# A change to a kernel

A Trainium2 kernel in raw Bass. Each change is traced through the code before it is run; then its result is given, and at the end why.

## The inputs

From the reference program:

~~~python
D_MODEL = 1024
BATCH = 1
SEQ = 512
DEPTH = 2
N_MIXERS = 2
N_A = (DEPTH + 1) // 2
N_B = DEPTH // 2
MLA_HEADS = 16
MLA_Q_RANK = 512
MLA_KV_RANK = 256
MLA_NOPE = 64
MLA_ROPE = 32
MLA_V = 64
MLA_IN = MLA_Q_RANK + MLA_KV_RANK + MLA_ROPE
DSA_HEADS = 16
DSA_KV_HEADS = 4
DSA_GROUP = DSA_HEADS // DSA_KV_HEADS
DSA_HEAD_DIM = 64
IDX_HEADS = 8
IDX_DIM = 64
TOPK_MAX = 256
DSA_IN = (DSA_HEADS * DSA_HEAD_DIM + 2 * DSA_KV_HEADS * DSA_HEAD_DIM
          + IDX_HEADS * IDX_DIM + IDX_DIM + IDX_HEADS)
MEM_LEN = 256
XA_HEADS = 4
XA_HEAD_DIM = D_MODEL // XA_HEADS
FFN_HIDDEN = -(-8 * D_MODEL // (3 * 256)) * 256
REL_BUCKETS = 32
REL_MAX_DIST = 128
Q_BLOCK = 128
ROPE_BASE = 10000.0
LN_EPS = 1e-5
RMS_EPS = 1e-6
ALPHA = (2 * DEPTH) ** 0.25
BETA = (8 * DEPTH) ** -0.25
gather_rows = jax.vmap(lambda table, idx: table[idx])
DEPTH_2 = 1
ATTN_W = D_MODEL // 2
N_ATTN_HEADS = 8
HEAD_DIM = ATTN_W // N_ATTN_HEADS
POOL_W = D_MODEL - ATTN_W
D_FF = 2816
CONV_W = 3
def setup_inputs(seed=0):
    out = dict(first_inputs(seed))
    for name, value in second_inputs(seed + 1).items():
        if name != "x":
            out[name + "_2"] = value
    return out
def setup_inputs(seed=0):
    import zlib
    import numpy as np
    out = dict(_drawn_inputs(seed))
    spreads = {}
    factors = {'mla_q_norm': 8.0,
     'mla_kv_norm': 8.0,
     'norm1_g_2': 8.0,
     'norm2_g_2': 8.0,
     'pool_scale_2': 3.237,
     'ffn_conv_b_2': 8.0,
     'final_g_2': 2.878}
    for name, (base, spread) in spreads.items():
        noise = np.random.default_rng([zlib.crc32(name.encode()), seed]).standard_normal(out[name].shape)
        drawn = base * np.exp(spread * noise) if base else spread * noise
        out[name] = __import__('jax').numpy.asarray(drawn.astype(out[name].dtype))
    for name, factor in factors.items():
        out[name] = (out[name] * factor).astype(out[name].dtype)
    return out
~~~

## The kernel

This version passes the check below. Parts that the changes do not touch are left out, as marked.

~~~python
from contextlib import ExitStack
import numpy as np
import concourse.bass as bass
from concourse import mybir
ALU = mybir.AluOpType
ACT = mybir.ActivationFunctionType
F32 = mybir.dt.float32
F32R = mybir.dt.float32r
BF16 = mybir.dt.bfloat16
I32 = mybir.dt.int32
P = 128
S, D, MEM = 512, 1024, 256
# ... lines 13 to 28 left out
UW = 2048
STAGES = [
# ... lines 31 to 36 left out
    ("fox_u", 2, 4), ("fox_f", 1, 1), ("fox_qk", 4, 8), ("fox_v", 2, 8), ("fox_pool", 1, 4), ("fox_o", 4, 8),
    ("ffn_in2", 22, 44), ("ffn_down2", 11, 0),
]
UNIT0, TILE0, UNITS, TILES = {}, {}, {}, {}
_u, _t = 0, 4
for _name, _nu, _nt in STAGES:
    UNIT0[_name], TILE0[_name], UNITS[_name], TILES[_name] = _u, _t, _nu, _nt
# ... lines 44 to 46 left out
LOADED = []
for _name, _nu, _ in STAGES:
    for _ in range(_nu):
        LOADED.append((LOADED[-2] if len(LOADED) > 1 else 0) + 16 * LOADS.get(_name, 2))
STEP0 = {"mla": 4, "xa0": 68, "dsa": 84, "xa1": 148, "fox": 164}
FILLS = ["x0", "mla_o", "ln0", "xa0_o", "dsa_o", "ln3", "xa1_o", "fox_o"]
# ... lines 53 to 115 left out
def build_program(nc, A, consts, out):
    ctx = ExitStack()
    with ctx:
# ... lines 119 to 132 left out
        RAW = keep("RAW", [P, 2, UW])
        WH = keep("WH", [P, 2, UW], F32R)
        WL = keep("WL", [P, 2, UW], F32R)
# ... lines 136 to 254 left out
        w_loaded = [sem("w_loaded0"), sem("w_loaded1")]
        slot_cleared = sem("slot_cleared")
        w_hi = sem("w_hi")
        w_split = sem("w_split")
        tile_ready = sem("tile_ready")
# ... lines 260 to 308 left out
        keys_padded = sem("keys_padded")
# ... lines 310 to 391 left out
        EVEN0 = {"mla_o": 1, "fox_o": 1 + HEADS // 2}
        W_HALF = [slice(0, UW // 2), slice(UW // 2, UW)]
        SHARED = {"ln1": UNIT0["xa_o0"] + 5, "ln2": UNIT0["ffn_down0"] + 12,
                  "ln4": UNIT0["xa_o1"] + 5, "ln5": UNIT0["ffn_down1"] + 12}
# ... lines 396 to 398 left out
        def f32(ap):
            return ap.bitcast(F32)
# ... lines 401 to 452 left out
        SOURCES = {
# ... lines 454 to 456 left out
            "fox_qk": wide(fox_w, 0), "fox_v": wide(fox_w, 1024), "fox_f": narrow(fox_w, 1536, P),
            "fox_u": wide(fox_w, 1544), "fox_pool": pool_w, "fox_o": wide(A["w_out_2"][0], 0),
# ... lines 459 to 467 left out
        def _(sp):
# ... lines 469 to 477 left out
            def load(name, i, j):
                u0 = UNIT0[name]
                slot = (u0 + j) % 2
                src = SOURCES[name] if name in SOURCES else None
                if not (isinstance(i, int) and u0 + i < 2):
                    sp.wait_ge(w_split, i + (u0 - 1))
                parts = src(i, RAW[:, slot, :])
                for dst, part in parts:
                    sp.dma_start(dst, part).then_inc(w_loaded[slot], 16)
# ... lines 487 to 567 left out
        def split_hi(act, u, par, wait):
            act.wait_ge(w_loaded[par], wait[2])
            if wait[0] is not None:
                act.wait_ge(wait[0], wait[1])
            nc.scalar.activation(WH[:, par, :], RAW[:, par, :], ACT.Copy).then_inc(w_hi, 1)
        def split_lo(dve, u, par):
            dve.wait_ge(w_hi, u + 1)
            nc.vector.tensor_tensor(WL[:, par, :], RAW[:, par, :], f32(WH[:, par, :]),
                                    ALU.subtract).then_inc(w_split, 1)
        def next_hi(act, name, i, j, used, count):
            u = UNIT0[name] + 2
            if isinstance(i, int) and u + i >= N_UNITS:
                return
            par = (UNIT0[name] + j) % 2
            loads = LOADED[u + i] if isinstance(i, int) else (i - j) * 16 + LOADED[u + j]
            split_hi(act, u + i, par, (used, count, loads))
        def next_lo(dve, name, i, j):
            u = UNIT0[name] + 2
            if isinstance(i, int) and u + i >= N_UNITS:
                return
            split_lo(dve, u + i, (UNIT0[name] + j) % 2)
        @block.tensor
        def _(pe):
# ... lines 591 to 609 left out
            def wcols(slot, n, k0, k1, nch=DC):
                return [(WH[:, slot, c * n + k0:c * n + k1], WL[:, slot, c * n + k0:c * n + k1]) for c in range(nch)]
            def xpairs(hi=XH, lo=XL, nch=DC, c0=0):
                return [(hi[:, c0 + c, :], lo[:, c0 + c, :]) for c in range(nch)]
            def wait_unit(name, i):
                pe.wait_ge(w_split, i + (UNIT0[name] + 1))
            def wide_stage(name, xs, fill=None, order=range(DC), behind=None, halves=False, amid=None):
                def first():
                    wait_unit(name, 0)
                    slot = UNIT0[name] % 2
# ... lines 620 to 629 left out
                def unit(i, j):
                    wait_unit(name, i)
                    slot = (UNIT0[name] + j) % 2
# ... lines 633 to 678 left out
            def in_halves(name, xs, fill, amid=None):
                t = TILE0[name]
                slots = [(UNIT0[name] + u) % 2 for u in range(2)]
# ... lines 682 to 800 left out
            slot = UNIT0["mla_in"] % 2
            wait_unit("mla_in", 0)
            for c in range(DC):
                pe.wait_ge(x_split, FILL0["x0"] + max(c, 1) + 1)
                for k in range(2):
                    w = slice(256 * c + P * k, 256 * c + P * k + P)
                    ops = [(a[:, slot, w], b[:, c, :]) for a, b in ((WH, XH), (WH, XL), (WL, XH))]
# ... lines 808 to 815 left out
            def down_tiles(i, first, n):
                wait_unit("mla_in", i)
                for k in range(n):
                    t = t0 + first + k
                    tile_start(t)
                    w = wcols((UNIT0["mla_in"] + i) % 2, P * n, P * k, P * k + P)
# ... lines 822 to 827 left out
            def up_keys_values(i):
                wait_unit("mla_ukv", i)
                slot = (UNIT0["mla_ukv"] + i) % 2
# ... lines 831 to 858 left out
            for i in range(4):
                wait_unit("mla_uq", i)
                slot = (UNIT0["mla_uq"] + i) % 2
# ... lines 862 to 893 left out
            def cross_attention(layer, stage):
# ... lines 895 to 897 left out
                def unit(first):
                    def one(i, j):
                        v = i + first
                        wait_unit(name, v)
                        slot = (UNIT0[name] + j) % 2
# ... lines 903 to 943 left out
            def down_stage(f):
                name = f"ffn_down{f}"
                def unit(i, j, first, last):
                    wait_unit(name, i)
                    pe.wait_ge(hid_split, i * 2 + (FC * f + 2))
                    slot = (UNIT0[name] + j) % 2
                    for n in (6, 7, 0, 1, 2, 3, 4, 5) if first else range(DC):
# ... lines 951 to 953 left out
                        for c in range(2):
                            x = i * 2 + c
                            w = [h[:, slot, D * c + P * n:D * c + P * n + P] for h in (WH, WL)]
# ... lines 957 to 984 left out
            slot = UNIT0["dsa_ki"] % 2
# ... lines 986 to 1008 left out
            for i in range(4):
                wait_unit("dsa_q", i)
                slot = (UNIT0["dsa_q"] + i) % 2
# ... lines 1012 to 1029 left out
            slot = UNIT0["dsa_k"] % 2
# ... lines 1031 to 1035 left out
            row_tiles(TILE0["dsa_v"], wcols(UNIT0["dsa_v"] % 2, 256, 0, 256), 256)
# ... lines 1037 to 1042 left out
            def bias_group(kb, kg2, par):
                n = NQ - kb
                done = sum(4 * (NQ - b) for b in range(kb))
                pe.wait_ge(bias_free, kg2 * 2 * n + (BIAS_CREDIT + done + (par - 1) * n))
                for k in range(8):
                    by_act = kb < 3 and k % 4 == 0
                    if by_act:
                        pe.wait_ge(steps_act, kg2 * 4 + (8 * kb + 2 * par + k // 4 + 1))
                    elif kb < 3:
                        pe.wait_ge(steps_dve, kg2 * 12 + (24 * kb + 6 * par + k - k // 4))
                    else:
                        pe.wait_ge(steps_dve, kg2 * 16 + (72 + 8 * par + k + 1))
                    for qb in range(kb, NQ):
                        for part in range(3):
                            mm = nc.tensor.matmul(bank[4 * par + qb][:, 64 * k:64 * k + 64],
# ... lines 1058 to 1060 left out
            for kb in range(NQ):
                with pe.Fori(0, 2) as kg2:
                    for par in range(2):
                        bias_group(kb, kg2, par)
# ... lines 1065 to 1078 left out
            pe.wait_ge(keys_padded, 2)
# ... lines 1080 to 1087 left out
            slot = UNIT0["fox_f"] % 2
# ... lines 1089 to 1092 left out
            for i in range(2):
                wait_unit("fox_v", i)
                row_tiles(TILE0["fox_v"] + 4 * i, wcols((UNIT0["fox_v"] + i) % 2, 256, 0, 256), 256)
            wait_unit("fox_pool", 0)
            slot = UNIT0["fox_pool"] % 2
            for g in range(4):
                t = TILE0["fox_pool"] + g
                tile_start(t)
                pe.wait_ge(pool_split, g + 1)
                three(bank[t % 4][:, :], [(WH[:, slot, P * g:P * g + P], WL[:, slot, P * g:P * g + P])],
                      [(PLH[:, g, :], PLL[:, g, :])]).then_inc(tile_ready, 1)
            pe.wait_ge(tile_free, TILE0["fox_o"])
            pe.wait_ge(gates_set, 4)
            pe.wait_ge(gates_in, 16 * 6)
            pe.wait_ge(keys_padded, 4)
# ... lines 1108 to 1114 left out
            attention("fox", 1, 8, fox_logits, head_av("fox", pair_of_heads(VF)), o_split("fox_o", FILL0["fox_o"] + 4),
                      not_staged)
            wide_stage("fox_o", xpairs(), "fox_o", (4, 5, 6, 7, 0, 1, 2, 3))
# ... lines 1118 to 1143 left out
        def _(act):
# ... lines 1145 to 1150 left out
            split_hi(act, 0, 0, (None, 0, LOADED[0]))
# ... lines 1152 to 1155 left out
            split_hi(act, 1, 1, (None, 0, LOADED[1]))
            def after_unit(name, i, j, tiles_through):
                next_hi(act, name, i, j, tile_ready, tiles_through)
            t0 = TILE0["mla_in"]
            def down_out(i, first, dsts):
# ... lines 1161 to 1163 left out
                after_unit("mla_in", i, i, t0 + first + len(dsts))
# ... lines 1165 to 1202 left out
            after_unit("mla_ukv", 0, 0, TILE0["mla_ukv"] + 8)
# ... lines 1204 to 1207 left out
            after_unit("mla_ukv", 1, 1, TILE0["mla_ukv"] + 16)
            for i in range(4):
# ... lines 1210 to 1214 left out
                after_unit("mla_uq", i, i, TILE0["mla_uq"] + 3 * i + 3)
# ... lines 1216 to 1255 left out
            def wide_units(name, per_unit, pairs=None):
                def unit(i, j):
                    per_unit(i, j)
                    after_unit(name, i, j, i * 2 + (TILE0[name] + 2))
# ... lines 1260 to 1262 left out
            def proj_and_memory(stage, layer):
                for i in range(4):
# ... lines 1265 to 1269 left out
                    after_unit(stage, i, i, TILE0[stage] + 2 * i + 2)
# ... lines 1271 to 1347 left out
            def cross_attention(layer, stage):
                proj_and_memory(stage, layer)
                name = f"xa_kv{layer}"
                def kv(first):
                    def unit(i, j):
# ... lines 1353 to 1361 left out
                        after_unit(name, v, j, v * 2 + (TILE0[name] + 2))
# ... lines 1363 to 1382 left out
                for i in range(4):
                    if i in (0, 3):
                        mod_load(MOD_N * layer + i // 3)
                    after_unit(f"xa_o{layer}", i, i, TILE0[f"xa_o{layer}"] + 2 * i + 2)
                half_ln(f"ln{3 * layer + 1}")
            def hidden(f):
                name = f"ffn_in{f}"
                def unit(i, j):
# ... lines 1391 to 1395 left out
                    if early:
                        after_unit(name, i, j, t + 2)
# ... lines 1398 to 1412 left out
                    if f < 2 and not early:
                        after_unit(name, i, j, t + 2)
                    act.wait_ge(tile_free, t + 2)
                    copy(HH[:, bass.ds(i, 1), :], HF[:, j, :]).then_inc(hid_hi, 1)
                    if f == 2 and not early:
                        after_unit(name, i, j, t + 2)
# ... lines 1419 to 1433 left out
            for i in range(2):
                after_unit("dsa_qi", i, i, TILE0["dsa_qi"] + 2 * i + 2)
# ... lines 1436 to 1447 left out
            after_unit("dsa_ki", 0, 0, t + 3)
            for i in range(4):
# ... lines 1450 to 1459 left out
                after_unit("dsa_q", i, i, TILE0["dsa_q"] + 2 * i + 2)
# ... lines 1461 to 1464 left out
            after_unit("dsa_k", 0, 0, TILE0["dsa_k"] + 2)
# ... lines 1466 to 1486 left out
            def bias_out(kb, kg2, par):
                act.wait_ge(step_used, kg2 * 16 + (32 * kb + 8 * par + 8 + 8))
                for qb in range(kb, NQ):
                    src = bank[4 * par + qb][:, :].rearrange("q (k h) -> q h k", h=HEADS)
                    k0 = kg2 * 64 + (32 * par + P * kb + BOFF[qb])
                    copy(BI[:, :, bass.ds(k0, 32)], src).then_inc(bias_free, 1)
            steps(0, 0, (0, 4))
            act.wait_ge(scores_moved, 1)
            for n in range(1, 12):
                steps(n // 4, n % 4, (0, 4))
                bias_out((n - 1) // 4, (n - 1) % 4 // 2, (n - 1) % 2)
            bias_out(2, 1, 1)
            with act.Fori(0, 2) as kg2:
                for par in range(2):
                    bias_out(3, kg2, par)
            def o_copy(g, hh):
                r = head_rows(hh)
                copy(QD[r, hh // 2, :], bank[6 + hh % 2][r, :]).then_inc(o_copied, 1)
            act.sem_inc(o_copied, 2)
            attention("dsa", 1, 16, None, o_copy)
            for c in range(DC):
                act.wait_ge(o_copied, 2 + HEADS)
                if c == 0:
                    act.wait_ge(av_done, STEP0["dsa"] + 64)
                copy(XH[:, c, :], QD[:, c, :]).then_inc(x_hi, 1)
            after_unit("dsa_v", 0, 0, TILE0["dsa_v"] + 4)
            cross_attention(1, "dsa_o")
            hidden(1)
            def rms(name, ready, var_bank, gain, offset, hi, before=None):
                norm(name, ready, var_bank, lambda c: gain[:, c:c + 1],
                     None if offset is None else (lambda c: offset[:, c:c + 1]), False, hi, XT, before=before)
            next_hi(act, "ffn_down1", 10, 10, y_ready, 2 * DC)
            for h in range(2):
                half_squared_by_act("ln5", h)
            half_deviation("ln5", 0)
            half_shift("ln5", 0)
            half_deviation("ln5", 1)
            half_shift("ln5", 1, range(2))
            half_deviation("rms1", 0)
            act.wait_ge(mod_out, 4)
            half_shift("rms1", 0)
            half_shift("ln5", 1, range(2, DC))
            half_deviation("rms1", 1)
            half_shift("rms1", 1)
            for i in range(2):
                after_unit("fox_u", i, i, TILE0["fox_u"] + 2 * i + 2)
                for k in range(2):
                    t = TILE0["fox_u"] + 2 * i + k
                    act.wait_ge(tile_ready, t + 1)
                    copy(UF[:, 2 * i + k, :], bank[t % 4][:, :]).then_inc(tile_free, 1)
            t = TILE0["fox_f"]
            act.wait_ge(tile_ready, t + 1)
            act.wait_ge(gate_in, 16)
            nc.scalar.activation(FG[:, 0, :], bank[t % 4][:, :], ACT.Identity, bias=BF[:, 0:1]).then_inc(tile_free, 1)
            act.wait_ge(tile_free, t + 1)
            nc.scalar.activation(FG[:, 1, :], FG[:, 0, :], ACT.Abs).then_inc(f_act, 1)
            act.wait_ge(f_act, 1)
            nc.scalar.activation(FG[:, 1, :], FG[:, 1, :], ACT.Exp, scale=-1.0).then_inc(f_act, 1)
            act.wait_ge(f_act, 2)
            nc.scalar.activation(FG[:, 1, :], FG[:, 1, :], ACT.Ln, bias=EPS[:, 2:3]).then_inc(f_act, 1)
            after_unit("fox_f", 0, 0, t + 1)
            for i in range(4):
                for k in range(2):
                    t = TILE0["fox_qk"] + 2 * i + k
                    act.wait_ge(tile_ready, t + 1)
                    if i < 2:
                        copy(QF[:, 2 * i + k, :], bank[t % 4][:, :]).then_inc(tile_free, 1)
                    else:
                        copy(QF[0:64, 2 * i + k, :], bank[t % 4][0:64, :])
                        copy(KO[64:128, 2 * i + k - 4, :], bank[t % 4][64:128, :]).then_inc(tile_free, 1)
                after_unit("fox_qk", i, i, TILE0["fox_qk"] + 2 * i + 2)
                act.wait_ge(pool_dve, POOL_DONE[i])
                copy(PLH[:, i, :], PW[:, 0, :]).then_inc(pool_hi, 1)
            for i in range(2):
                for k in range(NQ):
# ... lines 1562 to 1568 stand in the diff
                sc = COLS["pool_scale"] + g
                nc.scalar.activation(UF[:, g, :], bank[t % 4][:, :], ACT.Copy, scale=COL[:, sc:sc + 1]).then_inc(tile_free, 1)
# ... lines 1571 to 1577 stand in the diff
                nc.scalar.activation(SQ2[c // 4][:, c % 4, :], XT[:, c, :], ACT.Square).then_inc(gate_squared, 1)
            for i in range(4):
                gate_square(2 * i)
                if i < 3:
                    after_unit("fox_o", i, i, TILE0["fox_o"] + 2 * i + 2)
                    gate_square(2 * i + 1)
            for h in range(2):
                if h == 0:
                    act.wait_ge(half_in, 5)
                else:
                    act.wait_ge(tile_free, TILE0["fox_o"] + DC)
                nc.scalar.activation(half_square(DC - 1, h), XT[:, DC - 1, HALF[h]], ACT.Square).then_inc(gate_squared, 1)
            for h in range(2):
                half_deviation("rms2", h)
                half_shift("rms2", h)
            hidden(2)
            final = COLS["final"]
            def end_gain(c):
                nc.scalar.activation(GX[:, c, :], XT[:, c, :], ACT.Copy,
                                     scale=COL[:, final + c:final + c + 1]).then_inc(gained_act, 1)
            for c in range(DC):
                act.wait_ge(y_free, DC * 2 + c + 1)
                nc.scalar.activation(SQT[:, c, :], XT[:, c, :], ACT.Square).then_inc(end_squared, 1)
                if c in (1, 3, 5, 6):
                    end_gain(c)
            act.wait_ge(end_var, 1)
            nc.scalar.activation(RS[:, :], bank[4][:, 0:NQ], ACT.Ln, bias=EPS[:, 1:2]).then_inc(end_std, 1)
            act.wait_ge(end_std, 1)
            nc.scalar.activation(RI[:, :], RS[:, :], ACT.Exp, scale=-0.5).then_inc(end_std, 1)
            act.wait_ge(end_std, 2)
            for b, right in ((0, 0), (2, 0), (1, 1), (3, 1)):
                act.wait_ge(f_mm, NQ * right + b + 1)
                src = bank[5 + b if b < NQ - 1 else 0] if right else bank[b]
                nc.scalar.activation(ON[:, b, S * right:S * right + S], src[:, :], ACT.Copy,
                                     scale=RI[:, b:b + 1]).then_inc(out_act, 1)
            for n, b in enumerate((1, 3)):
                act.wait_ge(out_act, 3 + n)
                act.dma_start(out[0, P * b:P * b + P, S:D], ON[:, b, S:D]).then_inc(stored, 16)
        @block.vector
        def _(dve):
            for s in (max_done, negmax_done, rsum_done, probs_ready):
                dve.sem_inc(s, 4)
            dve.sem_inc(even_split, 1)
            nc.vector.memset(VR[:, :, :], 0.0).then_inc(cols_done, 1)
            for k, value in enumerate((LN_EPS, RMS_EPS, 1.0)):
                nc.vector.memset(EPS[:, k:k + 1], value).then_inc(eps_done, 1)
            nc.vector.memset(BF[:, :], 0.0).then_inc(eps_done, 1)
            split_lo(dve, 0, 0)
            for c in range(DC):
                dve.wait_ge(x_upper, c + 1)
                nc.vector.tensor_tensor(XL[:, c, :], bank[c][:, :], f32(XH[:, c, :]), ALU.subtract).then_inc(x_split, 1)
            split_lo(dve, 1, 1)
            two_pi = 2.0 * np.pi
            c1 = float(np.float32(6.28125))
            rest = np.array(two_pi - c1, np.float32).view(np.uint32) & np.uint32(0xFFFFF000)
            c2 = float(rest.view(np.float32))
            c3 = float(np.float32(two_pi - c1 - c2))
            magic = float(1.5 * 2 ** 23)
            edge = 3.1415925
            n = [0]
            def link(ins):
                n[0] += 1
                ins.then_inc(trig, 1)
                dve.wait_ge(trig, n[0])
            dve.wait_ge(pos_in, 16)
            dve.wait_ge(small_in, 32)
            link(nc.vector.tensor_copy(TRN[:, :], POSI[:, :]))
            link(nc.vector.tensor_scalar(ANG[:, :], TRN[:, :], KC[:, K_FREQ:K_FREQ + 1], None, ALU.mult))
            for k in range(2):
# ... lines 1647 to 1655 left out
                if k == 0:
                    next_lo(dve, "mla_in", 0, 0)
# ... lines 1658 to 1672 left out
            def rank_lows(cs, count):
                for n, c in enumerate(cs):
                    dve.wait_ge(c_affine, count + 2 * n + 2)
                    nc.vector.tensor_tensor(CL[:, c, :], CR[:, c, :], f32(CH[:, c, :]), ALU.subtract).then_inc(c_split, 1)
# ... lines 1677 to 1684 left out
            for i in range(1, 3):
                next_lo(dve, "mla_in", i, i)
            normalise_rank(1, (4, 5), 0)
            rank_lows((4, 5), 2)
            next_lo(dve, "mla_in", 3, 3)
            dve.wait_ge(trig_act, 1)
            rope(0)
            next_lo(dve, "mla_ukv", 0, 0)
            normalise_rank(0, (0, 1, 2, 3), 3)
            rank_lows((0, 1, 2, 3), 10)
            next_lo(dve, "mla_ukv", 1, 1)
            for i in range(4):
                rope(i + 1)
                next_lo(dve, "mla_uq", i, i)
# ... lines 1699 to 1747 left out
            def o_lo(fill, hi0):
                def out_tile(g, k):
                    dve.wait_ge(x_hi, hi0 + k + 1)
                    nc.vector.tensor_tensor(XL[:, k, :], bank[4 + k % 4][:, :], f32(XH[:, k, :]),
                                            ALU.subtract).then_inc(x_split, 1)
                return out_tile
            def head_lo(fill, hi0):
                def out_tile(g, hh):
# ... lines 1756 to 1760 left out
                    nc.vector.tensor_tensor(XL[r, pair, :], bank[6 + hh % 2][r, :], f32(XH[r, pair, :]),
                                            ALU.subtract).then_inc(x_split if hh % 2 else even_split, 1)
# ... lines 1763 to 1766 left out
            def proj_units(stage, gain=None, split_last=True, between=None):
                def unit(i, j):
                    for k in range(2):
# ... lines 1770 to 1773 left out
                        if stage in ("xa_o0", "xa_o1", "fox_o") and (i, k) == (3, 1):
# ... lines 1775 to 1792 left out
                    if split_last or not (isinstance(i, int) and i == 3):
                        next_lo(dve, stage, i, j)
# ... lines 1795 to 1798 left out
            def norm(name, src, mean_bank, ready, last_lo=None):
                k = NORM_I[name]
                if mean_bank is not None:
                    dve.wait_ge(mean_ready, k + 1)
                    for c in range(DC):
                        dve.wait_ge(*ready(c))
                        nc.vector.tensor_tensor(ZB[:, c, :], ZB[:, c, :], mean_bank[:, :], ALU.subtract).then_inc(centred, 1)
# ... lines 1806 to 1809 left out
            def half_centre(name, ready, h):
                dve.wait_ge(half_mean, CENTRED[name, h] + 1)
                for c in range(DC):
                    dve.wait_ge(*ready(c))
                    z = ZB[:, c, HALF[h]]
                    nc.vector.tensor_tensor(z, z, bank[4 + 2 * h][:, HALF[h]], ALU.subtract).then_inc(half_centred, 1)
            def shared_lo(name):
                u, cols = SHARED[name], W_HALF[0]
                dve.wait_ge(w_hi, u + 1)
                dve.wait_ge(w_part, SHARED_N[name])
                nc.vector.tensor_tensor(WL[:, u % 2, cols], RAW[:, u % 2, cols], f32(WH[:, u % 2, cols]),
                                        ALU.subtract).then_inc(w_split, 1)
# ... lines 1822 to 1824 left out
            def half_low(name, h, src, c):
                dve.wait_ge(half_hi, 8 * SPLIT[name, h] + c + 1)
                nc.vector.tensor_tensor(XL[:, c, HALF[h]], src[:, c, HALF[h]], f32(XH[:, c, HALF[h]]),
                                        ALU.subtract).then_inc(half_split, 1)
# ... lines 1829 to 1846 left out
            def low(fill, src, c):
                dve.wait_ge(x_hi, c + (x_hi0(fill) + 1))
                tile = bass.ds(c, 1)
                nc.vector.tensor_tensor(XL[:, tile, :], src[:, tile, :], f32(XH[:, tile, :]),
                                        ALU.subtract).then_inc(x_split, 1)
# ... lines 1852 to 1877 left out
            def cross_attention(layer, stage):
                def memory_lows(i):
                    for n in range(4) if i == 2 else ():
                        dve.wait_ge(m_hi, 4 * layer + n + 1)
                        nc.vector.tensor_tensor(ML[:, 2 * n:2 * n + 2, :],
                                                bank[4 + n][:, :].rearrange("p (c m) -> p c m", m=MEM),
                                                f32(MH[:, 2 * n:2 * n + 2, :]), ALU.subtract).then_inc(m_split, 1)
                def first_lows():
                    for v in range(3):
                        next_lo(dve, f"xa_kv{layer}", v, v % 2)
                ln_proj(3 * layer, stage, memory_lows, first_lows)
                for v in range(3, 8):
                    next_lo(dve, f"xa_kv{layer}", v, v % 2)
                    for c in KV_CHUNKS[v]:
                        low(f"ln{3 * layer}", XT, c)
                by_pairs(dve, 4, lambda i, j: next_lo(dve, f"xa_q{layer}", i, j))
# ... lines 1894 to 1905 left out
            def hidden(f):
                name = f"ffn_in{f}"
                def unit(i, j):
# ... lines 1909 to 1911 left out
                    if early:
                        next_lo(dve, name, i, j)
# ... lines 1914 to 1931 left out
                    if f < 2 and not early:
                        next_lo(dve, name, i, j)
                    dve.wait_ge(hid_hi, i + (FC * f + 1))
                    nc.vector.tensor_tensor(HL[:, bass.ds(i, 1), :], HF[:, j, :], f32(HH[:, bass.ds(i, 1), :]),
                                            ALU.subtract).then_inc(hid_split, 1)
                    if f == 2 and not early:
                        next_lo(dve, name, i, j)
# ... lines 1939 to 1944 left out
                next_lo(dve, down, 0, 0)
                with dve.Fori(0, 4) as pair:
                    for j in range(2):
                        next_lo(dve, down, pair * 2 + (1 + j), 1 + j)
                opening = UNIT0[down] + 11
                for c in range(DC):
# ... lines 1951 to 1956 left out
                    elif f < 2:
                        nc.vector.scalar_tensor_tensor(out=ZB[:, c, :], in0=XT[:, c, :], scalar=ALPHA, in1=bank[c][:, :],
                                                       op0=ALU.mult, op1=ALU.add).then_inc(y_free, 1)
                        if c < 4:
                            cols = slice(UW // 4 * c, UW // 4 * c + UW // 4)
                            dve.wait_ge(w_hi, opening + 1)
                            ins = nc.vector.tensor_tensor(WL[:, opening % 2, cols], RAW[:, opening % 2, cols],
                                                          f32(WH[:, opening % 2, cols]), ALU.subtract)
                            if c == 3:
                                ins.then_inc(w_split, 1)
# ... lines 1967 to 1977 left out
            for i in range(2):
                next_lo(dve, "dsa_qi", i, i)
            next_lo(dve, "dsa_ki", 0, 0)
# ... lines 1981 to 2018 left out
            nc.vector.tensor_scalar(PQ[:, :], PK[:, :], KC[:, K_THR:K_THR + 1], None, ALU.subtract).then_inc(offsets_done, 1)
# ... lines 2020 to 2052 left out
            for h in range(2):
                nc.vector.memset(K_D[64 - 64 * h:128 - 64 * h, h, :], 0.0).then_inc(keys_padded, 1)
# ... lines 2055 to 2057 left out
            dve.wait_ge(w_split, UNIT0["dsa_v"] + 2)
            next_lo(dve, "dsa_v", 0, 0)
            cross_attention(1, "dsa_o")
            hidden(1)
            def mod_gains():
                mod_columns(1)
                dve.wait_ge(mod_out, 2)
                for gain, sc, g in ((G1, 8, "norm1"), (G2, 32, "norm2")):
                    nc.vector.scalar_tensor_tensor(out=gain[:, :], in0=MODC[:, sc:sc + 8], scalar=1.0,
                                                   in1=COL[:, COLS[g]:COLS[g] + 8], op0=ALU.add,
                                                   op1=ALU.mult).then_inc(mod_out, 1)
            def x_square(h, c):
                dve.wait_ge(half_affine, affine_step("ln5", h, c))
                x = XT[:, c, HALF[h]]
                nc.vector.tensor_tensor(half_square(c, h), x, x, ALU.mult).then_inc(x_squared["dve"], 1)
            half_centres("ln5", lambda c: (y_free, DC + c + 1), mod_gains)
            for h in range(2):
                dve.wait_ge(half_std, 2 * RANK["ln5", h] + 2)
                for c in range(DC):
                    half_scale("ln5", h, ZB, c)
                if h == 0:
                    for c in X_SQUARES["dve"]:
                        x_square(0, c)
            half_finish("rms1", 0, XT, ZB)
            for c in X_SQUARES["dve"]:
                x_square(1, c)
            half_finish("rms1", 1, XT, ZB)
            for i in range(2):
                next_lo(dve, "fox_u", i, i)
            next_lo(dve, "fox_f", 0, 0)
            dve.wait_ge(tile_free, TILE0["fox_f"] + 1)
            dve.wait_ge(f_act, 3)
            nc.vector.scalar_tensor_tensor(out=FG[:, 2, :], in0=FG[:, 0, :], scalar=0.0, in1=FG[:, 1, :],
                                           op0=ALU.min, op1=ALU.subtract).then_inc(f_dve, 1)
            dve.wait_ge(f_dve, 1)
            nc.vector.memset(FG[:, 1, :], 1.0).then_inc(f_dve, 1)
            dve.wait_ge(f_dve, 2)
            nc.vector.tensor_tensor_scan(FG[:, 3, :], FG[:, 1, :], FG[:, 2, :], 0.0, ALU.mult, ALU.add).then_inc(f_dve, 2)
            n_pool = [0]
            def pool(ins):
                n_pool[0] += 1
                ins.then_inc(pool_dve, 1)
                dve.wait_ge(pool_dve, n_pool[0])
            for g, w in enumerate(WINDOWS):
                u = UF[:, g, :]
                dve.wait_ge(tile_free, TILE0["fox_u"] + g + 1)
                if g:
                    dve.wait_ge(pool_hi, g)
                src = u
                for d in range(g + 1):
                    dst = PW[:, 1 + d % 2, :]
                    s = 1 << d
                    pool(nc.vector.tensor_copy(dst[:, 0:s], src[:, 0:s]))
                    pool(nc.vector.tensor_tensor(dst[:, s:S], src[:, s:S], src[:, 0:S - s], ALU.add))
                    src = dst
                pool(nc.vector.tensor_tensor(PW[:, 0, 0:16], src[:, 0:16], KC[:, K_CNT + 16 * g:K_CNT + 16 * g + 16], ALU.mult))
                nc.vector.tensor_tensor(PW[:, 0, 0:16], PW[:, 0, 0:16], u[:, 0:16], ALU.subtract)
                pool(nc.vector.scalar_tensor_tensor(out=PW[:, 0, 16:S], in0=src[:, 16:S], scalar=1.0 / w, in1=u[:, 16:S],
                                                    op0=ALU.mult, op1=ALU.subtract))
                dve.wait_ge(pool_hi, g + 1)
                nc.vector.tensor_tensor(PLL[:, g, :], PW[:, 0, :], f32(PLH[:, g, :]), ALU.subtract).then_inc(pool_split, 1)
                next_lo(dve, "fox_qk", g, g)
            heads = slice(0, FOXH)
            dve.wait_ge(f_dve, 4)
            nc.vector.tensor_scalar(FG[heads, 0, :], FG[heads, 3, :], 8.0, None, ALU.mult).then_inc(f_dve, 1)
            for k in range(3):
                dve.wait_ge(f_dve, 5 + 2 * k)
                nc.vector.tensor_copy(F3[heads, 0, k, :], FG[heads, k, :]).then_inc(f_dve, 1)
                dve.wait_ge(f_dve, 6 + 2 * k)
                if k < 2:
# ... lines 2128 to 2140 stand in the diff
                if h == 0:
                    dve.wait_ge(w_upper, 1)
                else:
                    dve.wait_ge(w_hi, u + 1)
                ins = nc.vector.tensor_tensor(WL[:, u % 2, cols], RAW[:, u % 2, cols], f32(WH[:, u % 2, cols]), ALU.subtract)
                if h:
                    ins.then_inc(w_split, 1)
                half_finish("rms2", h, XT, ZB)
            hidden(2)
            dve.wait_ge(end_std, 2)
            for b, right in ((1, 0), (3, 0), (0, 1), (2, 1)):
                dve.wait_ge(f_mm, NQ * right + b + 1)
                nc.vector.tensor_scalar(ON[:, b, S * right:S * right + S], bank[5 + b if right else b][:, :], RI[:, b:b + 1],
                                        None, ALU.mult).then_inc(out_dve, 1)
        @block.gpsimd
        def _(pool):
            nc.gpsimd.memset(RAW[:, 1, DC * P:], 0.0).then_inc(slot_cleared, 1)
            pool.dma_start(POSI[:, :], A["positions"].broadcast_to((P, S))).then_inc(pos_in, 16)
            pool.wait_ge(cols_done, 1)
            ROWS = [(0, COLS["ln_g"], A["ln_g"].rearrange("a b (c p) -> (a b c) p", p=P)),
                    (0, COLS["ln_b"], A["ln_b"].rearrange("a b (c p) -> (a b c) p", p=P)),
                    (0, COLS["q_norm"], A["mla_q_norm"].rearrange("a (c p) -> (a c) p", p=P)),
                    (0, COLS["kv_norm"], A["mla_kv_norm"].rearrange("a (c p) -> (a c) p", p=P)),
                    (0, COLS["norm1"], A["norm1_g_2"].rearrange("a (c p) -> (a c) p", p=P)),
                    (0, COLS["norm2"], A["norm2_g_2"].rearrange("a (c p) -> (a c) p", p=P)),
                    (0, COLS["final"], A["final_g_2"].rearrange("(c p) -> c p", p=P)),
                    (1, COLS["pool_scale"], A["pool_scale_2"].rearrange("a (c p) -> (a c) p", p=P)),
                    (1, COLS["conv_b"], A["ffn_conv_b_2"].rearrange("a (c p) -> (a c) p", p=P)),
                    (1, COLS["mod_b"], A["mod_b_2"].rearrange("a (c p) -> (a c) p", p=P)),
                    (1, COLS["c"], A["c_2"].rearrange("a (c p) -> (a c) p", p=P)),
                    (2, COLS["conv_w0"], A["ffn_conv_w_2"][0, 0:1].rearrange("a (c p) -> (a c) p", p=P)),
                    (2, COLS["conv_w1"], A["ffn_conv_w_2"][0, 1:2].rearrange("a (c p) -> (a c) p", p=P)),
                    (3, COLS["conv_w2"], A["ffn_conv_w_2"][0, 2:3].rearrange("a (c p) -> (a c) p", p=P))]
            for k, col, src in ROWS:
                p0 = col - P * k
                pool.dma_start(VR[p0:p0 + src.shape[0], k, :], src).then_inc(rows_in, 16)
            pool.wait_ge(eps_done, 4)
            pool.dma_start(BF[0:FOXH, :], A["b_f_2"].rearrange("a h -> h a")).then_inc(gate_in, 16)
            for c in range(DC):
                pool.wait_ge(x_split, FILL0["x0"] + c + 1)
                nc.gpsimd.tensor_tensor(XT[:, c, :], f32(XH[:, c, :]), f32(XL[:, c, :]), ALU.add).then_inc(x_kept, 1)
            def mean_sum(idx, tile):
                for c in range(1, MEAN_TILES[idx]):
                    pool.wait_ge(*tile(c))
                    if c > 1:
                        pool.wait_ge(z_summed, SUMMED[idx] - MEAN_TILES[idx] + c)
                    nc.gpsimd.tensor_tensor(ZS[:, :], ZB[:, 0, :] if c == 1 else ZS[:, :], ZB[:, c, :],
                                            ALU.add).then_inc(z_summed, 1)
            def half_highs(name, h, src):
                for c in range(DC):
                    pool.wait_ge(half_affine, affine_step(name, h, c))
                    nc.gpsimd.tensor_copy(XH[:, c, HALF[h]], src[:, c, HALF[h]]).then_inc(half_hi, 1)
            def shared_lo(name):
                u, cols = SHARED[name], W_HALF[1]
                pool.wait_ge(w_hi, u + 1)
                nc.gpsimd.tensor_tensor(WL[:, u % 2, cols], RAW[:, u % 2, cols], f32(WH[:, u % 2, cols]),
                                        ALU.subtract).then_inc(w_part, 1)
            def proj_sum(idx, stage):
                mean_sum(idx, lambda c: (tile_free, TILE0[stage] + c + 1))
            def down_sum(idx, f):
                mean_sum(idx, lambda c: (y_free, DC * f + c + 1))
            def cross_attention(layer):
                name = f"xa{layer}"
                pool.dma_start(MN[:, :, :], A["mem"][0].rearrange("(b p) d -> p b d", p=P)).then_inc(mem_in, 16)
                proj_sum(3 * layer, ("mla_o", "dsa_o")[layer])
                k = NORM_I[f"ln{3 * layer}"]
                pool.wait_ge(mean_ready, k + 1)
                for c in range(1, DC):
                    pool.wait_ge(squared, 8 * k + c + 1)
# ... lines 2210 to 2234 left out
            def rel(ins):
                n_rel[0] += 1
                ins.then_inc(rel_step, 1)
                pool.wait_ge(rel_step, n_rel[0])
            rel(nc.gpsimd.tensor_copy(PK[:, :], PI[:, :]))
            quarter = [slice(BUCKETS * j, BUCKETS * j + BUCKETS) for j in range(4)]
            for j in range(4):
                rel(nc.gpsimd.tensor_copy(PKE[quarter[j], 0, :], PK[quarter[j], :].rearrange("p (s j) -> p j s", j=4)[:, j, :]))
            rel(nc.gpsimd.tensor_scalar(PKE[:, 1, :], PKE[:, 0, :], -1.0, 0.5, ALU.mult, ALU.add))
            rel(nc.gpsimd.tensor_tensor(DW[:, 0, 0, :], RB[:, 0, :], RB[:, 1, :], ALU.subtract))
            rel(nc.gpsimd.tensor_tensor(DW[:, 1, 0, :], DW[:, 0, 0, :], RB[:, 2, :], ALU.add))
            rel(nc.gpsimd.tensor_scalar(DW[:, 1, 0, :], DW[:, 1, 0, :], 0.5, None, ALU.mult))
            for v in range(2):
                for k in range(3):
                    rel(nc.gpsimd.tensor_copy(DB[:, v, k, :], DW[:, v, k, :]))
                    rel(nc.gpsimd.tensor_tensor(DW[:, v, k + 1, :], DW[:, v, k, :], DB[:, v, k, :], ALU.subtract))
                rel(nc.gpsimd.memset(DE[:, v, :, :], 0.0))
                for j in range(4):
                    rel(nc.gpsimd.tensor_copy(DE[quarter[j], v, :, HEADS * j:HEADS * j + HEADS], DB[quarter[j], v, :, :]))
            for name, n in (("dsa_q", 4), ("dsa_k", 1)):
                for i in range(n):
                    u = UNIT0[name] + i + 2
                    pool.wait_ge(w_split, u)
                    pool.wait_ge(w_hi, u + 1)
                    nc.gpsimd.tensor_tensor(WL[:, u % 2, :], RAW[:, u % 2, :], f32(WH[:, u % 2, :]),
                                            ALU.subtract).then_inc(w_split, 1)
            pool.wait_ge(tile_ready, TILE0["dsa_v"] + 4)
            rel(nc.gpsimd.tensor_copy(PKS[:, :, :], PKE[:, :, :]))
            rel(nc.gpsimd.tensor_copy(DEL[:, :, :, :], DE[:, :, :, :]))
            assert n_rel[0] == REL_N
            def mask(qb):
                return MK[:, BOFF[qb]:BOFF[qb] + P * qb + P]
            pool.wait_ge(masked_step, NQ)
            for qb in range(1, NQ):
                nc.gpsimd.tensor_tensor(mask(qb), mask(qb), cm(qb), ALU.add).then_inc(masked_step, 1)
            pool.wait_ge(masked_step, 2 * NQ - 1)
            pool.wait_ge(bias_free, BIAS_CREDIT + 40)
            def dsa_group(g):
                for i in range(16):
                    hh, qb = divmod(i, 4)
                    w = P * qb + P
                    pool.wait_ge(max_done, g * 16 + (STEP0["dsa"] + i - 1))
                    cols = slice(BOFF[qb], BOFF[qb] + w)
                    nc.gpsimd.tensor_tensor(BB[:, i % 2, 0:w], BI[:, bass.ds(g * 4 + hh, 1), cols], MK[:, cols],
                                            ALU.add).then_inc(bias_staged, 1)
            with pool.Fori(0, 4) as g:
                dsa_group(g)
            pool.wait_ge(av_done, STEP0["dsa"] + 64)
            cross_attention(1)
            down_sum(5, 1)
            shared_lo("ln5")
            for h in range(2):
                for c in X_SQUARES["pool"]:
                    pool.wait_ge(half_affine, affine_step("ln5", h, c))
                    x = XT[:, c, HALF[h]]
                    nc.gpsimd.tensor_tensor(half_square(c, h), x, x, ALU.mult).then_inc(x_squared["pool"], 1)
                half_highs("rms1", h, ZB)
            pool.wait_ge(y_free, 2 * DC)
            for g in (GQ, GK):
                nc.gpsimd.memset(g[:, :, :], 0.0).then_inc(gates_set, 1)
            pool.wait_ge(gates_set, 2)
            for g in (GQ, GK):
                nc.gpsimd.memset(g[0:6, :, :], 1.0).then_inc(gates_set, 1)
            nc.gpsimd.memset(KO[0:64, :, :], 0.0).then_inc(keys_padded, 1)
            pool.wait_ge(half_split, 8 * SPLIT["rms1", 1] + 8)
            nc.gpsimd.memset(QF[64:128, 4:8, :], 0.0).then_inc(keys_padded, 1)
            pool.wait_ge(gates_set, 4)
            pool.wait_ge(f_dve, 11)
# ... lines 2303 to 2308 stand in the diff
                    pool.wait_ge(gate_summed, c - 1)
                nc.gpsimd.tensor_tensor(ZS[:, :], SQ2[0][:, 0, :] if c == 1 else ZS[:, :], SQ2[c // 4][:, c % 4, :],
                                        ALU.add).then_inc(gate_summed, 1)
            u = UNIT0["fox_o"] + 5
            pool.wait_ge(w_loaded[u % 2], LOADED[u])
            pool.wait_ge(tile_ready, TILE0["fox_o"] + DC)
            pool.wait_ge(w_hi, u)
            for cols, done in zip(W_HALF, (w_upper, w_hi)):
                nc.gpsimd.tensor_copy(WH[:, u % 2, cols], RAW[:, u % 2, cols]).then_inc(done, 1)
            for h in range(2):
                half_highs("rms2", h, ZB)
            for c in range(1, DC - 1):
                pool.wait_ge(end_squared, c + 1)
                if c > 1:
                    pool.wait_ge(end_summed, c - 1)
                nc.gpsimd.tensor_tensor(ZS[:, :], SQT[:, 0, :] if c == 1 else ZS[:, :], SQT[:, c, :],
                                        ALU.add).then_inc(end_summed, 1)
_INS = ["x", "mem", "positions", "rel_bias", "mla_w_in", "mla_q_norm", "mla_w_uq", "mla_kv_norm", "mla_w_ukv", "mla_w_o",
        "dsa_w_in", "dsa_w_o", "xa_w_q", "xa_w_kv", "xa_w_o", "ffn_w_in", "ffn_w_down", "ln_g", "ln_b", "c_2", "mod_w_2",
        "mod_b_2", "norm1_g_2", "norm2_g_2", "w_in_2", "b_f_2", "pool_w_2", "pool_scale_2", "w_out_2", "ffn_up_2",
        "ffn_conv_w_2", "ffn_conv_b_2", "ffn_down_2", "final_g_2"]
def kernel(**inputs):
    import concourse.bacc as bacc
    from concourse.bass_utils import run_bass_kernel_spmd
    nc = bacc.Bacc("TRN2", target_bir_lowering=False, num_devices=1)
    arrays, A = {}, {}
    for name in _INS:
        a = np.ascontiguousarray(inputs[name])
        arrays[f"in_{name}"] = a
        A[name] = nc.dram_tensor(f"in_{name}", a.shape, mybir.dt.from_np(a.dtype), kind="ExternalInput").ap()
    k = shape_constants()
    arrays["in_shape_constants"] = k
    consts = nc.dram_tensor("in_shape_constants", k.shape, F32, kind="ExternalInput").ap()
    out = nc.dram_tensor("out", (1, S, D), F32, kind="ExternalOutput").ap()
    build_program(nc, A, consts, out)
    r = run_bass_kernel_spmd(nc, [arrays], core_ids=[0])
    return r.results[0]["out"]
~~~

## The check

Each version is built for the chip and then run in the instruction-level simulator with its race detector on. The run must end, and the outputs must be finite and agree with the reference within bounds. A version can fail by a data race, a semaphore race, a deadlock, NaN or inf, wrong values, a read of memory that it has not written, or a refusal by the build. The simulator fills memory that was never written with NaN and refuses most reads of bytes that still belong to an earlier tile. The race detector takes semaphore waits and drains, with what follows from them, as order. Queue order serves between TensorE's matmuls and transposes, except in the row-tile case below; on another engine it does not order a compute instruction's write after an earlier compute instruction's read, whatever the distance. It also counts as data races, when nothing orders them, two engines on one PSUM bank and 32-partition quadrant, reads included; two matmuls from different row tiles of one tiling mode into one bank and quadrant; and two Pool instructions in which different Q7 cores both read or both write the same 16 partitions, the cores being counted from each operand's start partition. A wait on an engine's compute instruction covers its earlier compute instructions. Most reads of SBUF or PSUM bytes last written under another tensor's name are refused, padding included.

## Change 1, to the kernel above

~~~diff
--- before.py
+++ after.py
@@ -1562,7 +1562,8 @@
                     t = TILE0["fox_v"] + 4 * i + k
                     act.wait_ge(tile_ready, t + 1)
                     copy(VF[:, k, 256 * i:256 * i + 256], bank[t % 4][:, 0:256]).then_inc(tile_free, 1)
-                after_unit("fox_v", i, i, TILE0["fox_v"] + 4 * i + 4)
+                if i == 0:
+                    after_unit("fox_v", i, i, TILE0["fox_v"] + 4 * i + 4)
             for g in range(4):
                 t = TILE0["fox_pool"] + g
                 act.wait_ge(tile_ready, t + 1)
@@ -1571,7 +1572,6 @@
             for g in range(4):
                 act.wait_ge(tile_free, TILE0["fox_pool"] + g + 1)
                 copy(XH[:, 4 + g, :], UF[:, g, :]).then_inc(x_hi, 1)
-            after_unit("fox_pool", 0, 0, TILE0["fox_pool"] + 4)
             attention("fox", 1, 8, None, head_hi)
             def gate_square(c):
                 act.wait_ge(tile_free, TILE0["fox_o"] + c + 1)
@@ -2128,13 +2128,13 @@
                     nc.vector.tensor_tensor(FG[heads, k + 1, :], FG[heads, k, :], F3[heads, 0, k, :],
                                             ALU.subtract).then_inc(f_dve, 1)
             nc.vector.tensor_scalar(F3[heads, 1, :, :], F3[heads, 0, :, :], -1.0, None, ALU.mult).then_inc(f_dve, 1)
-            for i in range(2):
-                next_lo(dve, "fox_v", i, i)
+            next_lo(dve, "fox_v", 0, 0)
             for g in range(4):
                 dve.wait_ge(x_hi, x_hi0("fox_o") + g + 1)
                 nc.vector.tensor_tensor(XL[:, 4 + g, :], UF[:, g, :], f32(XH[:, 4 + g, :]), ALU.subtract).then_inc(x_split, 1)
-            next_lo(dve, "fox_pool", 0, 0)
             attention("fox", 1, 8, 0.125, lambda g, i: cm(i % 4), head_lo("fox_o", x_hi0("fox_o") + 4))
+            u = UNIT0["fox_o"] + 3
+            dve.wait_ge(w_loaded[u % 2], LOADED[u])
             proj_units("fox_o", gain=16, split_last=False)
             u = UNIT0["fox_o"] + 5
             for h, cols in enumerate(W_HALF):
@@ -2303,6 +2303,19 @@
             for k in range(3):
                 for sign, dst in ((0, GQ[k:k + 1, :, :]), (1, GK[3 + k:4 + k, :, :])):
                     pool.dma_start(dst, F3[0:FOXH, sign, k, :]).then_inc(gates_in, 16)
+            u = UNIT0["fox_o"]
+            pool.wait_ge(keys_padded, 4)
+            pool.wait_ge(tile_ready, TILE0["fox_pool"] + 4)
+            pool.wait_ge(w_hi, u)
+            pool.wait_ge(w_split, u)
+            for k in range(2):
+                par = (u + k) % 2
+                pool.wait_ge(w_loaded[par], LOADED[u + k])
+                nc.gpsimd.tensor_copy(WH[:, par, :], RAW[:, par, :]).then_inc(w_hi, 1)
+            pool.wait_ge(w_hi, u + 2)
+            for k in range(2):
+                par = (u + k) % 2
+                nc.gpsimd.tensor_tensor(WL[:, par, :], RAW[:, par, :], f32(WH[:, par, :]), ALU.subtract).then_inc(w_split, 1)
             for c in range(1, DC - 1):
                 pool.wait_ge(gate_squared, c + 1)
                 if c > 1:
~~~

### Trace

1. Hunks in order.
 - Act, `fox_v` loop: `after_unit` is kept for i = 0 only.
 - Act, after the XH copies: `after_unit("fox_pool", ...)` is removed.
 - DVE: `next_lo` for `fox_v` 1 and `fox_pool` 0 are removed, and a wait on `w_loaded[u % 2]` with u = `UNIT0["fox_o"] + 3` is added before `proj_units`.
 - Pool: after the gate DMAs, four waits, two `tensor_copy` from RAW to WH (`w_hi`), a wait, and two subtracts into WL (`w_split`).

2. Unit numbers. Let U = `UNIT0["fox_u"]`. From STAGES, `fox_f` is U+2, `fox_qk` U+3..U+6, `fox_v` U+7 and U+8, `fox_pool` U+9, `fox_o` U+10..U+13, and `ffn_in2` starts at U+14. `next_hi` and `next_lo` treat unit `UNIT0[name] + 2 + i`. The kept call does U+9. The removed calls did U+10 and U+11, and Pool's u = U+10 with k = 0, 1 covers exactly these. Each unit is still split once.

3. Counts on entering the Pool block. Act's last `w_hi` before the block is for U+9, which brings it to U+10. DVE's `next_lo(dve, "fox_v", 0, 0)` brings `w_split` to U+10. Pool waits for both at U+10, then raises `w_hi` to U+12 and `w_split` to U+12. The values agree with the constants elsewhere: PE's `i + (UNIT0[name] + 1)` gives U+11 and U+12 for `fox_o` units 0 and 1.

4. RAW. SP's load of unit n waits for `w_split` >= n - 1. U+10 needs U+9 and U+11 needs U+10, both reached without the Pool block. Pool waits `LOADED[u + k]` on `w_loaded[par]`, par = (u + k) % 2, the slot that `load` uses. Can a later load meet that wait? U+12 in the same slot needs `w_split` U+11, an increment that Pool issues only after both loads are seen. The wait is met only by the intended data.

5. WH and WL overwrites. U+10 lands on the slot of U+8 (`fox_v` 1), U+11 on that of U+9 (`fox_pool`). `pool.wait_ge(tile_ready, TILE0["fox_pool"] + 4)` comes after the last `fox_pool` matmul, so PE has read both slots. DVE's reads of WH and writes of WL for those units are covered by `w_split` U+10, and Act's writes by `w_hi` U+10.

6. Inside the block the subtract reads WH just written by the same engine. `pool.wait_ge(w_hi, u + 2)` stands between. Could Act supply one of the two increments? Act's next is U+12, behind `tile_ready` `TILE0["fox_o"] + 2`; PE's unit 0 waits for `w_split` U+11, which is after Pool's wait. Both increments are Pool's. The Q7 cores all work from partition 0 here, so no core crosses into another's partitions; the Trainium skill's warning that consecutive Pool instructions are no barrier is met by the semaphore wait as well.

7. Operand legality: both instructions have SBUF operands, [128, 2048] each. The later kept lines use `nc.gpsimd.tensor_copy(WH[:, u % 2, cols], RAW[:, u % 2, cols])`, and the dsa units use the same Pool subtract into WL, so the dtypes are used identically. No PSUM is touched, as the Trainium skill requires for GpSimd. The split into high and low parts stays a copy to F32R and an fp32 subtract.

8. Two engines now raise `w_split` around `fox_o`: Pool to U+11 and U+12, then DVE for U+12 (to U+13). Can DVE's increment overtake Pool's second? DVE's `split_lo` waits `w_hi` U+13, from Act's U+12 copy. That needs `tile_ready` `TILE0["fox_o"] + 2`, hence only `w_split` U+11, and the load of U+12, again U+11. Those waits alone would leave Pool's second subtract unordered, and PE's wait for U+12 could be met by DVE's increment.

9. The added DVE wait is the line to test against this. u = U+13; SP's load of U+13 waits for `w_split` >= U+12. Before `proj_units` DVE adds nothing to `w_split` past U+10, so only Pool's two increments can bring it to U+12. DVE therefore starts its U+12 split after Pool's second subtract: `dve.wait_ge(w_loaded[u % 2], LOADED[u])` closes the race. The next load on that slot is U+15, behind U+14, which needs DVE beyond this wait; no other increment can meet it.

10. Does that wait deadlock? U+13's load needs U+12's load (U+11) and `w_split` U+12, both from Pool, not from DVE. SP's lines between the `fox_o` loads are left out, so nothing is claimed from them.

11. Pool's place in the whole. Its gate memsets and `gates_in` DMAs precede the block, so PE's waits for `gates_set` 4, `gates_in` 96 and `keys_padded` 4 are fed before Pool blocks. `keys_padded` 4 is two DVE memsets plus Pool's own two, all earlier. `tile_ready` for `fox_pool` needs PE, Act and DVE work through U+9, none of which needs U+10. The `fox` attention call stages no bias on Pool, and Pool's next work, `gate_squared`, comes after `fox_o` tiles. No cycle appears.

12. Waits lost with removed blocks. Act lost `tile_ready` `fox_v`+8 and `fox_pool`+4, but waits every such tile in its copies. DVE lost `w_hi` U+11 and U+12; its XL[4..7] writes still wait on `x_hi`, which Act raises after `fox_pool` `tile_free`, and so after PE's earlier reads of XL.

13. Later reuse. Act's U+12 copy overwrites Pool's WH for U+10, behind `tile_ready` and so `w_split` U+11. Act's U+13 copy is behind `tile_ready` `fox_o`+4, so behind PE's wait for U+12. DVE's WL writes follow Act's `w_hi`. Pool's later `pool.wait_ge(w_hi, u)` with U+15 still counts Act's U+12, U+13 and U+14.

14. Weighing. No fault was found in values, counts or order. The riskiest new access is Pool's second WL subtract with its `w_split` increment beside DVE's next one, closed by DVE's wait on the load of U+13. The forecast is that the version ends and agrees with the reference.

Verdict before the run: it passes the check (chance of passing: 88 in 100).

### Result

The version passed the check.

## Why change 1 passed

A near version failed with a semaphore race:

~~~text
SemaphoreRace: Activation (I-15548) increments semaphore 103:w_hi from 137 to 138 and is not ordered after Pool (I-20690)'s wait for it >= 137, which can be met by Pool (I-20688) (incremented it to 137) and also by this update: on hardware the wait may pass after either.
~~~

From that version to this one:

~~~diff
--- before.py
+++ after.py
@@ -2134,4 +2134,6 @@
                 nc.vector.tensor_tensor(XL[:, 4 + g, :], UF[:, g, :], f32(XH[:, 4 + g, :]), ALU.subtract).then_inc(x_split, 1)
             attention("fox", 1, 8, 0.125, lambda g, i: cm(i % 4), head_lo("fox_o", x_hi0("fox_o") + 4))
+            u = UNIT0["fox_o"] + 3
+            dve.wait_ge(w_loaded[u % 2], LOADED[u])
             proj_units("fox_o", gain=16, split_last=False)
             u = UNIT0["fox_o"] + 5
@@ -2311,5 +2313,7 @@
                 pool.wait_ge(w_loaded[par], LOADED[u + k])
                 nc.gpsimd.tensor_copy(WH[:, par, :], RAW[:, par, :]).then_inc(w_hi, 1)
-                pool.wait_ge(w_hi, u + k + 1)
+            pool.wait_ge(w_hi, u + 2)
+            for k in range(2):
+                par = (u + k) % 2
                 nc.gpsimd.tensor_tensor(WL[:, par, :], RAW[:, par, :], f32(WH[:, par, :]), ALU.subtract).then_inc(w_split, 1)
             for c in range(1, DC - 1):
~~~

The easiest place to break is the `w_hi` count, which Pool and Act both raise around `fox_o`. From the message, 137 is `u + 2`, so u = `UNIT0["fox_o"]` = 135. Pool's two copies bring `w_hi` to 136 and 137, and Act's copy of unit 137 brings it to 138.

Act's copy waits for `LOADED[137]` and for `tile_ready` of the first two `fox_o` tiles. Both need only `w_split` >= 136: SP's load of unit 137 waits for it, and so does PE in `wait_unit("fox_o", 0)`. Pool's first subtract supplies that 136.

In the near version this subtract came before Pool's second copy and its wait, `pool.wait_ge(w_hi, u + k + 1)` with k = 1. Act could then raise `w_hi` while Pool's wait for 137 was still open, so the wait could pass on Act's update. That is the message's pair.

Here both copies and `pool.wait_ge(w_hi, u + 2)` precede the first subtract. `w_split` cannot reach 136 until the wait has passed, so Act's increment is ordered after it.

The deciding rule, from the message: an increment that could also meet a wait must be ordered after that wait or after the increments that the wait counts; in the near version Act's was ordered after neither. The units' slots and counts agree with the code, and the simulator passed. A run on a chip is not run.

The trace in hindsight. The forecast was right. Step 6 decided it: it asked whether Act could supply one of the two `w_hi` increments and closed that with PE's wait for `w_split` U+11, "which is after Pool's wait". With U = 125, that is `w_split` 136, which comes after Pool's wait for `w_hi` 137, the wait that the near version's message names.

Step 10 left SP's unprinted lines open; the pass settles that no deadlock came of them in the simulator. Steps 8 and 9 treat a separate `w_split` race, closed by `dve.wait_ge(w_loaded[u % 2], LOADED[u])`; the passing version does not have it. The second diff's two hunks were run only together, so this version without that line is not run.

To carry over. When a split moves to another engine that shares a counting semaphore, find the first increment that releases the other engine's next update, and check that every wait which that update could meet has passed before it, or that the increments which that wait counts come before it.
